# A change to a kernel

A Trainium2 kernel in Tile for eight cores. Each change is traced through the code before it is run; then its result is given, and at the end why.

## The inputs

From the reference program:

~~~python
D_MODEL = 1024
BATCH = 1
SEQ = 512
DEPTH = 2
HEAD_DIM = 64
QBLOCK = 128
N_A = 8
N_B = 8
N_B_KV = 2
WINDOW = 128
N_C = 8
N_IDX = 8
D_IDX = 32
TOPK_MAX = 256
N_D = 8
Q_LORA = 256
KV_LORA = 128
QK_NOPE = 64
QK_ROPE = 32
V_DIM = 64
ROPE_THETA = 10000.0
REL_BUCKETS = 32
REL_MAX_EXACT = 16
REL_MAX_DIST = 128
REL_SLOTS = N_B + N_C
D_FF = 4 * D_MODEL
EPS = 1e-6
EVEN_SIZES = (N_A * HEAD_DIM, N_A * HEAD_DIM, N_A * HEAD_DIM, N_A,
              N_B * HEAD_DIM, N_B_KV * HEAD_DIM, N_B_KV * HEAD_DIM)
EVEN_IN = sum(EVEN_SIZES)
EVEN_OUT = N_A * HEAD_DIM + N_B * HEAD_DIM
ODD_SIZES = (N_C * HEAD_DIM, HEAD_DIM, HEAD_DIM,
             N_IDX * D_IDX, D_IDX, N_IDX,
             Q_LORA, KV_LORA, QK_ROPE)
ODD_IN = sum(ODD_SIZES)
ODD_OUT = N_C * HEAD_DIM + N_D * V_DIM
kernel_name = "hybrid_fox_swa_dsa_mla_trunk"
_drawn_inputs = setup_float32
def setup_float32(seed: int = 0) -> dict:
    key = jax.random.key(0)
    ks = jax.random.split(key, 20)
    NE = (DEPTH + 1) // 2
    NO = DEPTH // 2
    f32 = jnp.float32
    def nrm(k, shape, fan_in):
        return jax.random.normal(k, shape, f32) * (fan_in ** -0.5)
    def gain(k, shape):
        return 1.0 + 0.02 * jax.random.normal(k, shape, f32)
    return {
        "x": jax.random.normal(ks[0], (BATCH, SEQ, D_MODEL), f32),
        "norm_mix_e": gain(ks[1], (NE, D_MODEL)),
        "w_in_e": nrm(ks[2], (NE, D_MODEL, EVEN_IN), D_MODEL),
        "b_forget": 2.0 + 0.5 * jax.random.normal(ks[3], (NE, N_A), f32),
        "sink_logits": 0.5 * jax.random.normal(ks[4], (NE, N_B), f32),
        "w_out_e": nrm(ks[5], (NE, EVEN_OUT, D_MODEL), EVEN_OUT),
        "norm_mix_o": gain(ks[6], (NO, D_MODEL)),
        "w_in_o": nrm(ks[7], (NO, D_MODEL, ODD_IN), D_MODEL),
        "norm_cq": gain(ks[8], (NO, Q_LORA)),
        "norm_ckv": gain(ks[9], (NO, KV_LORA)),
        "w_uq": nrm(ks[10], (NO, Q_LORA, N_D * (QK_NOPE + QK_ROPE)), Q_LORA),
        "w_ukv": nrm(ks[11], (NO, KV_LORA, N_D * (QK_NOPE + V_DIM)), KV_LORA),
        "w_out_o": nrm(ks[12], (NO, ODD_OUT, D_MODEL), ODD_OUT),
        "norm_mlp": gain(ks[13], (DEPTH, D_MODEL)),
        "w_mlp1": nrm(ks[14], (DEPTH, D_MODEL, D_FF), D_MODEL),
        "w_mlp2": nrm(ks[15], (DEPTH, D_FF, D_MODEL), D_FF),
        "rel_bias": 0.5 * jax.random.normal(ks[16], (REL_BUCKETS, REL_SLOTS), f32),
        "norm_final": gain(ks[17], (D_MODEL,)),
    }
def setup_float32(seed=0):
    import zlib
    import numpy as np
    out = dict(_drawn_inputs(seed))
    spreads = {}
    factors = {'norm_mix_e': 4.436,
     'sink_logits': 8.0,
     'norm_mix_o': 5.97,
     'norm_cq': 8.0,
     'norm_ckv': 8.0,
     'norm_final': 2.868}
    for name, (base, spread) in spreads.items():
        noise = np.random.default_rng([zlib.crc32(name.encode()), seed]).standard_normal(out[name].shape)
        drawn = base * np.exp(spread * noise) if base else spread * noise
        out[name] = __import__('jax').numpy.asarray(drawn.astype(out[name].dtype))
    for name, factor in factors.items():
        out[name] = (out[name] * factor).astype(out[name].dtype)
    return out
def setup_inputs():
    return {k: jnp.asarray(v).astype(jnp.bfloat16) for k, v in setup_float32(0).items()}
~~~

## The kernel

This version passes the check below. Parts that the changes do not touch are left out, as marked.

~~~python
import math
import numpy as np
import ml_dtypes
import concourse.bass as bass
from concourse import mybir
dt = mybir.dt
BF, HF, F32 = dt.bfloat16, dt.float16, dt.float32
ALU = mybir.AluOpType
ACT = mybir.ActivationFunctionType
AX = mybir.AxisListType
NB = ml_dtypes.bfloat16
NEG = -1e30
PE, ACTE, DVE, POOL = mybir.EngineType.PE, mybir.EngineType.Activation, mybir.EngineType.DVE, mybir.EngineType.Pool
G8 = [list(range(8))]
AXES = ("core_a", "core_b", "hbm")
def input_shard_spec():
    return {
        "w_mlp1": (None, None, AXES),
        "w_mlp2": (None, AXES, None),
    }
def _bucket(n):
    n = np.asarray(n)
    nf = n.astype(np.float32)
    large = 16 + (np.log(np.maximum(nf, np.float32(16.0)) / np.float32(16)) / np.float32(math.log(8.0)) * np.float32(16)).astype(np.int32)
    return np.where(n < 16, n, np.minimum(large, 31))
def _consts():
# ... lines 27 to 71 left out
    for cc in range(8):
# ... lines 73 to 81 left out
        C = np.concatenate([co, co], 0)
        S = np.concatenate([-si, si], 0)
# ... lines 84 to 88 left out
class K:
    def __init__(self, tc, ins, outs):
        self.tc, self.nc, self.ins, self.out = tc, tc.nc, ins, outs[0]
        self.n = 0
    def ps(self, dtype=F32, tag="ps"):
        self.n += 1
        return self.pp.tile([128, 512 if dtype == F32 else 1024], dtype, tag=tag, name="ps%d" % self.n)
    def t(self, pool, shape, dtype, tag=None):
        self.n += 1
        nm = "t%d" % self.n
        return pool.tile(shape, dtype, name=nm, tag=tag or nm)
    def warm(self, n, cols=512):
        if n:
            p = self.ps()
            for _ in range(n):
                self.nc.tensor.matmul(p[:, 0:cols], self.identb[:], self.warmsrc[:, 0:cols], start=True, stop=True)
    def coll(self, outs):
        return self.tc.collective(replica_groups=G8, shared_outs=outs, sems=len(outs))
    def a2a(self, cc, i, out, in_):
        inc = cc.remote_dma_broadcast_einops(out, in_, remote_sem=cc.sems[i], rearrange="R p S f -> S p R f")
        cc.wait_inc(cc.sems[i], inc, acquire=[out])
    def ag(self, cc, i, out, in_):
        inc = cc.remote_dma_broadcast_einops(out, in_, remote_sem=cc.sems[i], repeat="R p f -> S p R f")
        cc.wait_inc(cc.sems[i], inc, acquire=[out])
    def bc(self, r, nk):
        return r.unsqueeze(1).to_broadcast([r.shape[0], nk, 64])
    def gb(self, g, nk):
        return g.unsqueeze(2).to_broadcast([128, nk, 64])
    def stat_add(self, pool, st, x, n):
        nc = self.nc
        if not st:
            st += [self.ps(), 0]
        sq = self.t(pool, list(x.shape), BF)
        nc.scalar.activation(sq[:], x, ACT.Square)
        for k in range(x.shape[1]):
            nc.tensor.matmul(st[0][:, 0:64], self.onesb[:], sq[:, k, :], start=(st[1] == 0), stop=(st[1] == n - 1))
            st[1] += 1
    def stat_end(self, pool, st, dim, power=-0.5):
        nc = self.nc
        v = self.t(pool, [128, 64], F32)
        nc.scalar.activation(v[:], st[0][:, 0:64], ACT.Ln, scale=1.0 / dim, bias=self.eps[:])
        r = self.t(pool, [128, 64], F32)
        nc.scalar.activation(r[:], v[:], ACT.Exp, scale=power)
        return r
    def stat(self, pool, parts, dim, power=-0.5):
        st = []
        n = sum(x.shape[1] for x in parts)
        for x in parts:
            self.stat_add(pool, st, x, n)
        return self.stat_end(pool, st, dim, power)
    def split(self, pool, x, g, hi, lo):
        nc = self.nc
        nk = x.shape[1]
        xg = self.t(pool, [128, nk, 64], F32)
        nc.vector.tensor_tensor(xg[:], x, g, ALU.mult)
        nc.scalar.copy(hi, xg[:])
        nc.vector.tensor_sub(lo, xg[:], hi)
    def main(self):
        with self.tc.sbuf_pool(name="wt", bufs=1) as wt, self.tc.sbuf_pool(name="cst", bufs=1) as cst, \
                self.tc.psum_pool(name="pp", bufs=4) as pp:
            self.wt, self.cst, self.pp = wt, cst, pp
            self.hT = [self.t(wt, [128, 8, 128], HF) for _ in range(4)]
            with self.tc.sbuf_pool(name="ev", bufs=1) as ev:
                with self.tc.sbuf_pool(name="ea", bufs=1) as ea:
                    self.load(ea)
                    st = self.project(ea, ev)
                with self.tc.sbuf_pool(name="eb", bufs=1, reuse_waits="tile") as eb:
                    self.even(eb, *st)
            with self.tc.sbuf_pool(name="m0", bufs=1, reuse_waits="tile") as m0:
                self.x2 = self.mlp(m0, 0, self.x1)
            with self.tc.sbuf_pool(name="od", bufs=1, reuse_waits="tile") as od:
                self.odd(od)
            with self.tc.sbuf_pool(name="m1", bufs=1, reuse_waits="tile") as m1:
                x4 = self.mlp(m1, 1, self.x3)
    def load(self, ev):
        nc, wt, cst, ins = self.nc, self.wt, self.cst, self.ins
        C = _consts()
        D = {k: nc.inline_tensor(v, name="c_" + k) for k, v in C.items()}
        cvt = {"float32": F32, "float16": HF, "bfloat16": BF}
        def cload(k):
            v = C[k]
            t = self.t(cst, list(v.shape), cvt[str(v.dtype)])
            nc.sync.dma_start(out=t[:], in_=D[k][:, :])
            return t
# ... lines 173 to 183 left out
        def wseg(eng, pid, k0):
            kvh = pid // 4
            for o, off, n in ((256, pid * 64 + 1024, 64), (320, kvh * 64 + 2184, 64), (384, pid + 1536, 1), (0, pid * 64, 64),
                              (64, pid * 64 + 1544, 64), (128, pid * 64 + 512, 64), (192, kvh * 64 + 2056, 64)):
                src = bass.AP(tensor=w, offset=off + k0 * 128 * 2312, ap=[[2312, 128], [128 * 2312, 4], [1, n]])
                eng.dma_start(out=we[:, k0:k0 + 4, o:o + n], in_=src)
# ... lines 190 to 214 left out
        self.gT = self.t(cst, [128, 43], F32)
# ... lines 216 to 218 left out
        self.onesb = self.t(cst, [128, 128], BF)
# ... lines 220 to 222 left out
        self.eps = self.t(cst, [128, 1], F32)
# ... lines 224 to 228 left out
    def load2(self):
# ... lines 230 to 241 left out
        def woe(r):
            for e in range(2):
                nc.sync.dma_start(out=self.woe[64 * e:64 * e + 64, r:r + 4], in_=wo[512 * e + 64 * r:512 * e + 64 * r + 256, :].rearrange("(r p) n -> p r n", p=64))
        woe(0)
        dlc = nc.dram_tensor("bias_c", [8, 544], BF)
        dlb = nc.dram_tensor("bias_b", [1, 384], BF)
# ... lines 248 to 264 left out
        for k in range(0, 8, 2):
            nc.sync.dma_start(out=self.wio[:, k:k + 2], in_=ins["w_in_o"][0, 128 * k:128 * k + 256].rearrange("(k p) n -> p k n", p=128))
    def mlpw(self, i, gate=None):
        nc, wt, ins = self.nc, self.wt, self.ins
        self.w1[i] = self.t(wt, [128, 8, 512], BF, tag="w1")
        self.w2[i] = self.t(wt, [128, 4, 1024], BF, tag="w2")
        if gate is not None:
            nc.gpsimd.tensor_copy(self.w1[i][0:1, :, 0:1], gate)
            nc.gpsimd.tensor_copy(self.w2[i][0:1, :, 0:1], gate[:, 0:4])
        for c in range(2):
            nc.sync.dma_start(out=self.w1[i][:, 4 * c:4 * c + 4], in_=ins["w_mlp1"][i, 512 * c:512 * c + 512].rearrange("(k p) n -> p k n", p=128))
        for c in range(2):
            nc.sync.dma_start(out=self.w2[i][:, 2 * c:2 * c + 2], in_=ins["w_mlp2"][i, 256 * c:256 * c + 256].rearrange("(k p) n -> p k n", p=128))
# ... lines 278 to 280 left out
        def put(k, shape, dtype, dyn=False):
            t = self.t(cst, shape, dtype)
            nc.gpsimd.tensor_copy(t[0:1, 0:1], gate[:, 0])
            nc.sync.dma_start(out=t[:], in_=D[k][bass.ds(pid * 128, 128), :] if dyn else D[k][:, :])
            return t
# ... lines 286 to 298 left out
    def load4(self, gate):
        nc, wt, ins = self.nc, self.wt, self.ins
        self.woo = self.t(wt, [128, 8, 1024], BF, tag="wo")
        nc.gpsimd.tensor_copy(self.woo[0:1, :, 0:1], gate)
        for k in range(0, 8, 2):
            nc.sync.dma_start(out=self.woo[:, k:k + 2], in_=ins["w_out_o"][0, 128 * k:128 * k + 256].rearrange("(k p) n -> p k n", p=128))
# ... lines 305 to 318 left out
    def derive_q(self):
        nc, wt = self.nc, self.wt
        g = nc.gpsimd
        self.wq4 = self.t(wt, [128, 2, 8, 128], BF)
        uqv = self.wuq[:].rearrange("p k (h c) -> p k h c", h=8)
        for k in range(2):
            g.tensor_copy(self.wq4[:, k, :, 0:96], uqv[:, k])
            g.tensor_copy(self.wq4[:, k, :, 96:112], uqv[:, k, :, 80:96])
            g.tensor_copy(self.wq4[:, k, :, 112:128], uqv[:, k, :, 64:80])
    def derive_pe(self):
        nc = self.nc
        self.wukT = self.t(self.wt, [64, 8, 128], BF)
        self.pw = self.ps(BF, tag="ph")
        for h in range(8):
            nc.tensor.transpose(self.pw[0:64, 128 * h:128 * h + 128], self.wukv[:, h, 0:64], self.identb[:])
    def project(self, ea, ev):
# ... lines 335 to 341 left out
        def gw(k):
            nc.scalar.activation(wh[:, k, :], self.we[:, k, :], ACT.Copy, scale=ge[:, k:k + 1])
            nc.vector.scalar_tensor_tensor(wl[:, k, :], self.we[:, k, :], ge[:, k:k + 1], wh[:, k, :], ALU.mult, ALU.subtract)
# ... lines 345 to 351 left out
        pv = [self.ps(tag="ph"), self.ps(tag="ph")]
        pq, pk = self.ps(tag="ph"), self.ps(tag="ph")
        def mmv(k):
            for i, ww in enumerate((wh, wl)):
                st, sp = (k == 0 and i == 0), (k == 7 and i == 1)
                for b in range(4):
                    nc.tensor.matmul(pv[b // 2][:, 129 * (b % 2):129 * (b % 2) + 129], xT[:, k, 128 * b:128 * b + 128], ww[:, k, 256:385], start=(st and b % 2 == 0), stop=(sp and b % 2 == 1))
        def mmq(k):
            for i, ww in enumerate((wh, wl)):
                st, sp = (k == 0 and i == 0), (k == 7 and i == 1)
                nc.tensor.matmul(pq[:], ww[:, k, 0:128], xT[:, k, :], start=st, stop=sp)
                nc.tensor.matmul(pk[:], ww[:, k, 128:256], xT[:, k, :], start=st, stop=sp)
# ... lines 364 to 370 left out
        one = self.t(ev, [128, 1], F32)
# ... lines 372 to 385 left out
        Z = self.t(ev, [128, 4, 128], BF)
# ... lines 387 to 413 left out
        def mm1(o, c0, k):
            for i, ww in enumerate((wh, wl)):
                nc.tensor.matmul(o[:], ww[:, k, c0:c0 + 128], xT[:, k, :], start=False, stop=(k == 7 and i == 1))
# ... lines 417 to 427 left out
        QA, QB, KA, KB, KL = [self.t(ev, [128, 512], HF) for _ in range(5)]
# ... lines 429 to 461 left out
    def even(self, ev, vh, vl, Z, QA, QB, KA, KB, KL):
# ... lines 463 to 468 left out
        FT = self.t(ev, [128, 512], BF)
        def s1(it):
            b, isB = items[it]
            p = self.ps(tag="ph")
# ... lines 473 to 495 left out
        def s1m(it):
            p, w, n, k0, lo, bs = st[it]
            nm = self.t(ev, [128, 1], F32)
            nc.vector.tensor_reduce(nm[:], p[:, 0:w], AX.X, ALU.max, negate=True)
            P = self.t(ev, [128, 512], F32, tag="P%d" % (it % 4))
            rs = self.t(ev, [128, 1], F32)
            st[it] = (P, rs, n, k0, lo, bs)
            return lambda: nc.scalar.activation(P[:, 0:w], p[:, 0:w], ACT.Exp, bias=nm[:], accum_out=rs[:])
        def s1b(it):
            P, rs, n, k0, lo, bs = st[it]
            ri = self.t(ev, [128, 1], F32)
            nc.vector.reciprocal(ri[:], rs[:])
            Ph = self.t(ev, [128, 512], HF, tag="Ph%d" % (it % 3))
            Pl = self.t(ev, [128, 512], HF, tag="Pl%d" % (it % 3))
            nc.vector.tensor_scalar(Ph[:, 0:n], P[:, 0:n], ri[:], None, ALU.mult)
            nc.vector.scalar_tensor_tensor(Pl[:, 0:n], P[:, 0:n], ri[:], Ph[:, 0:n], ALU.mult, ALU.subtract)
            st[it] = (Ph, Pl, n, k0, lo, bs)
        def s2(it):
            Ph, Pl, n, k0, lo, bs = st[it]
            pt = self.ps(HF)
            for j, X in enumerate((Ph, Pl)):
                for kt in range(n // 128):
                    nc.tensor.transpose(pt[:, n * j + 128 * kt:n * j + 128 * kt + 128], X[:, 128 * kt:128 * kt + 128], self.identh[:])
            st[it] = (pt, n, k0, lo, bs)
        def s2e(it):
            pt, n, k0, lo, bs = st[it]
            T2 = self.t(ev, [128, 1024], HF, tag="T2%d" % (it % 3))
            nc.scalar.copy(T2[:, 0:2 * n], pt[:, 0:2 * n])
            st[it] = (T2[:, 0:n], T2[:, n:2 * n], n, k0, lo, bs)
        def s3(it):
# ... lines 526 to 538 left out
        def s4(c):
            src = po[c][:, 0:256].rearrange("p (b S i) -> p b S i", b=2, S=8)
            nc.scalar.copy(sv[:, 0, 2 * c:2 * c + 2], src)
            nc.vector.tensor_sub(sv[:, 1, 2 * c:2 * c + 2], src, sv[:, 0, 2 * c:2 * c + 2])
        rcv = self.t(self.cst, [128, 8, 2, 64], HF)
        with self.coll([rcv[:]] + [h[:] for h in self.hT]) as cc:
            on = lambda f, i: f(i) if 0 <= i < 8 else None
            with self.tc.manual_schedule(engines={PE, ACTE, DVE, POOL}):
                self.derive()
                for it in range(8 + 4):
# ... lines 549 to 556 left out
                    if it == 0:
                        nc.scalar.copy(x0[:], p0[:, 0:512].rearrange("p (k t) -> p k t", k=8))
                        nc.scalar.copy(self.gT[:], p0[:, 512:555])
                    if it < 4:
                        self.warm((3, 2, 1, 0)[it])
# ... lines 562 to 576 left out
                    if it == 4:
                        lv0 = self.t(ev, [128, 64], F32)
                        nc.scalar.activation(lv0[:], st0[0][:, 0:64], ACT.Ln, scale=1.0 / 1024, bias=1.0)
                        s0 = self.t(ev, [128, 64], F32)
                        nc.scalar.activation(s0[:], lv0[:], ACT.Exp, scale=-0.5)
                        self.si2 = self.t(self.cst, [128, 64], F32)
                        nc.scalar.activation(self.si2[:], lv0[:], ACT.Exp)
                        self.gs = self.t(ev, [128, 8, 64], F32)
                        nc.gpsimd.tensor_tensor(self.gs[:], self.gb(self.gT[:, 16:24], 8), self.bc(s0[:], 8), ALU.mult)
                        self.gs2 = self.t(self.cst, [128, 8, 64], F32)
                        nc.gpsimd.tensor_tensor(self.gs2[:], self.gb(self.gT[:, 8:16], 8), self.bc(s0[:], 8), ALU.mult)
                        self.si1 = self.t(self.cst, [128, 64], F32)
                        nc.scalar.activation(self.si1[:], lv0[:], ACT.Exp, scale=0.5)
                        self.gi = self.t(self.cst, [128, 8, 64], F32)
                        nc.gpsimd.tensor_tensor(self.gi[:], self.gb(self.gT[:, 8:16], 8), self.bc(self.si1[:], 8), ALU.mult)
                    if it == 9:
                        s4(1)
# ... lines 594 to 599 left out
                for q in range(4):
                    px = self.ps()
                    for e in range(2):
                        d = 2 * q + e
                        for r in range(8):
                            for j in range(2):
                                nc.tensor.matmul(px[:, 64 * e:64 * e + 64], self.woe[:, r, 128 * d:128 * d + 128], rcv[:, r, j, :], start=(r == 0 and j == 0), stop=(r == 7 and j == 1))
                    nc.vector.tensor_add(self.x1[q][:], px[:, 0:128].rearrange("p (k t) -> p k t", k=2), x0[:, 2 * q:2 * q + 2])
                    self.mlp_in(cc, q, self.x1[q])
                    nc.vector.tensor_mul(self.xg1[q][:], self.x1[q][:], self.gs2[:, 2 * q:2 * q + 2])
    def mlp_in(self, cc, q, x):
        hs = self.t(self.cst, [128, 2, 64], HF)
        self.nc.vector.tensor_tensor(hs[:], x[:], self.gs[:, 2 * q:2 * q + 2], ALU.mult)
        self.ag(cc, 1 + q, self.hT[q][:], hs[:].rearrange("p k t -> p (k t)"))
    def mlp(self, mp, li, x1):
        nc = self.nc
        DT = HF if li == 0 else BF
        w1, w2 = self.w1[li], self.w2[li]
        hT = [h[:].bitcast(DT).rearrange("p R (k t) -> p R k t", k=2) for h in self.hT]
        rcv = [self.t(mp, [128, 8] + ([4, 32] if li else [2, 64]), DT) for _ in range(4)]
        outs = [r[:].rearrange("p R d t -> p R (d t)") for r in rcv]
        if li == 0:
            self.al = [self.t(self.cst, [128, 8, 2, 64], HF) for _ in range(2)]
            outs += [a[:].rearrange("p R c t -> p R (c t)") for a in self.al]
        else:
            self.ya = [self.t(mp, [32, 8, 1024], BF) for _ in range(2)]
            self.identr = self.t(mp, [128, 128], dt.float32r)
            outs += [y[:] for y in self.ya]
        xn = [self.t(self.cst, [128, 2, 64], F32) for _ in range(4)]
        self.x2l = xn
        with self.coll(outs) as cc:
            if li:
                nc.gpsimd.tensor_copy(self.identr[:], self.identf)
            us = self.t(mp, [128, 4, 512], DT)
            pm = [self.ps(tag="ph") for _ in range(4)]
            with self.tc.manual_schedule(engines={PE, ACTE, DVE, POOL}):
                if li == 0:
                    xg1 = self.xg1
                    self.load3()
                    self.derive_q()
                sx = [self.t(mp, [128, 2, 64], BF) for _ in range(4)]
                for q in range(4):
                    nc.scalar.activation(sx[q][:], x1[q][:], ACT.Square)
                def up(c, m):
                    for k in range(2):
                        nc.tensor.matmul(pm[m][:], w1[:, 2 * c + k, 128 * m:128 * m + 128], hT[c][:, :, k, :], start=(c == 0 and k == 0), stop=(c == 3 and k == 1))
                for c in range(2):
                    for m in range(4):
                        up(c, m)
                for m in range(4):
# ... lines 650 to 652 left out
                    if m == 3:
                        z, l, u = [x.rearrange("p (n h t) -> p h n t", h=2, t=32 if li else 256) for x in (pm[m][:], rl[:], us[:, m, :])]
                        nc.scalar.activation(l[:, 0], z[:, 0], ACT.Relu)
                        nc.vector.tensor_scalar(l[:, 1], z[:, 1], 0.0, None, ALU.max)
                        nc.vector.tensor_mul(u[:, 0], l[:, 0], l[:, 0])
                        nc.scalar.activation(u[:, 1], l[:, 1], ACT.Square)
                    elif m % 2:
                        nc.vector.tensor_scalar(rl[:], pm[m][:], 0.0, None, ALU.max)
                        nc.scalar.activation(us[:, m, :], rl[:], ACT.Square)
                    else:
                        nc.scalar.activation(rl[:], pm[m][:], ACT.Relu)
                        nc.vector.tensor_mul(us[:, m, :], rl[:], rl[:])
                if li == 0:
                    dn = lambda p, d, m: nc.tensor.matmul(p[:], w2[:, m, 128 * d:128 * d + 128], us[:, m, :], start=(m == 0), stop=(m == 3))
                    for q in range(4):
                        snd = self.t(mp, [128, 8, 2, 64], DT)
                        pd = [self.ps() for _ in range(2)]
                        if q == 0:
# ... lines 671 to 674 left out
                            for k in range(8):
                                nc.tensor.matmul(px[:, 0:64], self.onesb[:], sx[k // 2][:, k % 2, :], start=(k == 0), stop=(k == 7))
                            R2 = self.stat_end(mp, [px], 1024, -1.0)
                            if li == 0:
                                RG = self.t(mp, [128, 8, 64], F32)
# ... lines 680 to 686 left out
                        for dd in range(2):
                            d = 2 * q + dd
                            p = pd[dd]
                            for m in range(3 if q == 0 else 0, 4):
                                dn(p, d, m)
                            pv = p[:].rearrange("p (S t) -> p S t", S=8)
                            (nc.vector.tensor_copy, nc.scalar.copy)[dd](snd[:, :, dd, :], pv)
                        self.a2a(cc, q, outs[q], snd[:].rearrange("p R d t -> p R (d t)"))
                else:
                    usv = us[:].rearrange("p m (R h t) -> p m h R t", h=2, t=32)
                    def dn(p, d, h, m, first, last):
                        nc.tensor.matmul(p[:, 256 * (d % 2):256 * (d % 2) + 256], w2[:, m, 128 * d:128 * d + 128], usv[:, m, h], start=first, stop=last)
                    sn = {}
                    def half(h, j, p, ms):
                        for e in range(2):
                            for m in ms:
                                dn(p, 2 * j + e, h, m, m == 0 and (e == 0 or len(ms) == 4), m == 3 and (e == 1 or len(ms) == 4))
                    def evac(h, j, p):
                        c = j // 2
                        if j % 2 == 0:
                            sn[h, c] = self.t(mp, [128, 8, 4, 32], BF)
                        o = sn[h, c][:, :, 2 * (j % 2):2 * (j % 2) + 2]
                        (nc.scalar.copy if j % 2 else nc.vector.tensor_copy)(o.rearrange("p S d t -> p d S t"), p[:].rearrange("p (d S t) -> p d S t", d=2, S=8))
                        if j % 2:
                            self.a2a(cc, 2 * h + c, outs[2 * h + c], sn[h, c][:].rearrange("p S d t -> p S (d t)"))
                    pd = [self.ps() for _ in range(2)]
                    for j in range(2):
                        half(0, j, pd[j], (0, 1, 2))
                    pst = self.ps()
                    for k in range(8):
                        nc.tensor.matmul(pst[:, 0:64], self.onesb[:], sx[k // 2][:, k % 2, :], start=(k == 0), stop=(k == 7))
                    R2 = self.stat_end(mp, [pst], 1024, -1.0)
                    for j in range(4):
                        if j < 2:
                            p = pd[j]
                            half(0, j, p, (3,))
                        else:
                            p = self.ps()
                            half(0, j, p, range(4))
                        evac(0, j, p)
                    self.fin_half = {}
                    ident = lambda h, c: self.fin_gather(mp, rcv[2 * h + c], R2, h, c)
                    for j in range(2):
                        p = self.ps()
                        half(1, j, p, range(4))
                        evac(1, j, p)
                    ident(0, 0)
                    p = self.ps()
                    half(1, 2, p, range(4))
                    evac(1, 2, p)
                    ident(0, 1)
                    p = self.ps()
                    half(1, 3, p, range(4))
                    evac(1, 3, p)
                    self.fin_out(mp, cc, 0)
                    ident(1, 0)
                    ident(1, 1)
                    self.fin_out(mp, cc, 1)
                    nc.gpsimd.tensor_copy(self.ya[0][0:32, 0, 0:1], self.ya[0][0:32, 0, 0:1])
                    for h in range(2):
                        ov = self.out[0].rearrange("(b R i) f -> b i R f", b=4, R=8)
                        for b in range(2):
                            (nc.sync if h else nc.scalar).dma_start(out=ov[2 * h + b], in_=self.ya[h][16 * b:16 * b + 16])
                def gm(q):
                    p = self.ps()
                    for r_ in range(8):
                        nc.tensor.matmul(p[:, 0:128], (self.identh if li == 0 else self.identb)[:], rcv[q][:, r_].rearrange("p d t -> p (d t)"), start=(r_ == 0), stop=(r_ == 7))
                    return p[:, 0:128].rearrange("p (d t) -> p d t", d=2)
                def residual(q, p):
                    tm = self.t(mp, [128, 2, 64], F32)
                    nc.vector.tensor_tensor(tm[:], p, self.bc(R2[:], 2), ALU.mult)
                    nc.vector.tensor_add(xn[q][:], tm[:], x1[q][:])
                if li == 0:
                    self.hb = hb = self.t(self.cst, [128, 2, 8, 64], HF)
                    self.pA, self.pB, self.pC = [self.ps(tag="ph") for _ in range(3)]
                    self.st = st = self.ps()
                    sq = [self.t(mp, [128, 2, 64], BF) for _ in range(4)]
                    tm = [self.t(mp, [128, 2, 64], F32) for _ in range(4)]
                    tq = [self.t(mp, [128, 2, 64], F32) for _ in range(4)]
                    xg = [self.t(mp, [128, 2, 64], F32) for _ in range(4)]
                    def lo(q, eng):
                        eng.tensor_add(xg[q][:], tq[q][:], xg1[q][:])
                        eng.tensor_sub(hb[:, 1, 2 * q:2 * q + 2], xg[q][:], hb[:, 0, 2 * q:2 * q + 2])
                    def stq(q):
                        for k in range(2):
                            nc.tensor.matmul(st[:, 0:64], self.onesb[:], sq[q][:, k, :], start=(q == 0 and k == 0), stop=(q == 3 and k == 1))
                    if True:
                        p = [gm(0), gm(1), gm(2)]
                        T_ = lambda q: nc.vector.tensor_tensor(tq[q][:], p[q], RG[:, 2 * q:2 * q + 2], ALU.mult)
                        H_ = lambda q: nc.vector.tensor_add(hb[:, 0, 2 * q:2 * q + 2], tq[q][:], xg1[q][:])
                        M_ = lambda q: nc.vector.tensor_tensor(tm[q][:], p[q], self.bc(R2[:], 2), ALU.mult)
                        def X_(q):
                            nc.vector.tensor_add(xn[q][:], tm[q][:], x1[q][:])
                            nc.scalar.activation(sq[q][:], xn[q][:], ACT.Square)
                        for f, q in ((T_, 0), (T_, 1), (H_, 0), (T_, 2), (H_, 1), (M_, 0), (H_, 2), (M_, 1), (X_, 0), (M_, 2), (X_, 1), (X_, 2)):
                            f(q)
# ... lines 783 to 805 left out
                        self.odd_c(mp, cc, pay)
            return xn
    def odd_mm(self, p, groups, ks, js=(0, 1)):
        L = [(j, k, i) for j in js for k in ks for i, (g, nj) in enumerate(groups) if j < nj]
        for j, k, i in L:
            g = groups[i][0]
            ww = self.wio[:, k, g[0]:g[1]] if isinstance(g, tuple) else g[:, k, :]
            m = ww.shape[1]
            end = ks[-1] == 7 and (j, k, i) == L[-1] and js[-1] == max(g[1] for g in groups) - 1
            self.nc.tensor.matmul(p[0:m, 64 * i:64 * i + 64], ww, self.hb[:, j, k, :], start=(k == 0 and j == 0 and i == 0), stop=end)
    def odd_A(self, q, *js):
        self.odd_mm(self.pA, ((self.wk4, 2), (self.wkrs, 1), ((512, 640), 1), ((1192, 1320), 1)), (2 * q, 2 * q + 1), js or (0, 1))
    def odd_B(self, q, *js):
        self.odd_mm(self.pB, (((640, 768), 2), ((768, 896), 2), (self.wwi, 2)), (2 * q, 2 * q + 1), js or (0, 1))
    def odd_C(self):
        self.odd_mm(self.pC, (((936, 1064), 1), ((1064, 1192), 1)), range(8), (0,))
    def odd_c(self, mp, cc, pay):
        nc = self.nc
        T = lambda shape, dtype: self.t(self.cst, shape, dtype)
# ... lines 825 to 828 left out
        R = self.R = T([128, 64], F32)
        v = self.t(mp, [128, 64], F32)
        nc.scalar.activation(v[:], self.st[:, 0:64], ACT.Ln, scale=1.0 / 1024, bias=self.eps[:])
        nc.scalar.activation(v[:], v[:], ACT.Exp, scale=-0.5)
        nc.vector.tensor_mul(R[:], v[:], self.si1[:])
        kif = self.t(mp, [128, 64], F32)
        nc.vector.tensor_tensor(kif[0:96], pA[0:96, 0:64], R[0:96], ALU.mult)
        nc.scalar.copy(pay[0][0:96, 0, :], kif[0:96])
        nc.vector.tensor_tensor(pay[0][:, 1, :], pA[:, 128:192], R[:], ALU.mult)
        nc.vector.tensor_sub(pay[0][64:96, 0, :], kif[64:96], pay[0][64:96, 0, :])
# ... lines 839 to 844 left out
        ql = T([128, 2, 64], HF)
        nc.scalar.copy(qh[:], qf[:])
        ck = self.t(mp, [128, 64], F32)
        nc.vector.tensor_tensor(ck[:], pA[:, 192:256], R[:], ALU.mult)
        nc.vector.tensor_sub(ql[:], qf[:], qh[:])
        sk = self.t(mp, [128, 64], BF)
        nc.scalar.activation(sk[:], ck[:], ACT.Square)
        self.warm(10, 128)
        ps_ = self.ps()
        for j, (sl, qq) in enumerate(((self.selh, qh), (self.sell, ql))):
            for h in range(8):
                s = 96 * (h % 4)
                nc.tensor.matmul(ps_[0:96, 64 * h:64 * h + 64], sl[:, s:s + 96], qq[:, h // 4], start=(j == 0 and h == 0), stop=(j == 1 and h == 7))
        CR = self.t(mp, [128, 2, 64], F32)
        nc.vector.tensor_tensor(CR[:], cs[:, 0:2], self.bc(R[:], 2), ALU.mult)
# ... lines 860 to 868 left out
        qi = self.qi = T([96, 4, 8, 16], HF)
        nc.scalar.copy(qi[:].rearrange("p b h i -> p h b i"), ps_[0:96, :].rearrange("p (h b i) -> p h b i", h=8, b=4))
        p = self.ps()
        nc.tensor.matmul(p[:, 0:64], self.onesb[:], sk[:], start=True, stop=True)
# ... lines 873 to 877 left out
    def odd(self, od):
        nc = self.nc
        w = self.wio
        T = lambda shape, dtype, tag=None: self.t(od, shape, dtype, tag)
        hb, R = self.hb, self.R
# ... lines 883 to 887 left out
        L = T([128, 136], F32)
# ... lines 889 to 891 left out
        with self.tc.manual_schedule(engines={PE, ACTE, DVE, POOL}):
# ... lines 893 to 937 left out
            def topk(lo, hi):
                for j in range(lo, hi):
                    topk1(j)
            def topk1(j):
                nonlocal cur
                nc.vector.max(L[:, 8 + 8 * j:16 + 8 * j], cur)
                if j < 15:
                    nc.vector.match_replace(wk[j % 2][:], L[:, 8 + 8 * j:16 + 8 * j], cur, -3e38)
                    cur = wk[j % 2][:]
# ... lines 947 to 976 left out
            pol = self.ps(tag="ph")
            def tr(P, n, pt):
                for kt in range(n // 128):
                    nc.tensor.transpose(pt[:, 128 * kt:128 * kt + 128], P[:, 128 * kt:128 * kt + 128], self.identh[:])
            def m1(b):
                n = 128 * (b + 1)
                p = self.ps()
                nc.tensor.matmul(p[:, 0:n], qab[:, b].rearrange("p h i -> p (h i)"), kvB[:, 0, 0:b + 1], start=True, stop=False)
                nc.tensor.matmul(p[:, 0:n], qrT[64:128, b].rearrange("p h i -> p (h i)"), kvB[64:128, 1, 0:b + 1], start=False, stop=False)
                nc.tensor.matmul(p[:, n - 128:n], self.identb[:], self.cd, start=False, stop=True)
                nm = T([128, 1], F32)
                nc.vector.tensor_reduce(nm[:], p[:, 0:n], AX.X, ALU.max, negate=True)
                P = T([128, 512], HF)
                nc.scalar.activation(P[:, 0:n], p[:, 0:n], ACT.Exp, bias=nm[:])
                st[b] = (P, n)
            def m2(b):
                P, n = st[b]
                pt = self.ps(HF)
                tr(P, n, pt)
                st[b] = (pt, n)
            def m3(b):
                pt, n = st[b]
                PT = T([128, 512], HF)
                nc.scalar.copy(PT[:, 0:n], pt[:, 0:n])
                st[b] = PT
            def m4(b, o, lhs):
                for kt in range(b + 1):
                    nc.tensor.matmul(o[:, 128 * b:128 * b + 128], lhs(kt), st[b][:, 128 * kt:128 * kt + 128], start=(kt == 0), stop=(kt == b))
# ... lines 1005 to 1037 left out
            hold = [self.ps(tag="ph") for _ in range(3)]
            dslot = {0: (hold[0], 0), 2: (hold[0], 128), 1: (hold[1], 0), 3: (hold[2], 0)}
            dl_ = {}
            def d1(b, first):
                n = 128 * (b + 1)
                p, o = dslot[b]
                dl_[b] = p[:, o:o + n]
                nc.tensor.matmul(dl_[b], qc[:, b].rearrange("p h i -> p (h i)"), kvA[0:64, 1, 0:b + 1], start=first, stop=False)
                nc.tensor.matmul(dl_[b], self.flip16, self.btc[:, 128 * (3 - b):512], start=False, stop=False)
# ... lines 1047 to 1069 left out
            for b in (3, 0, 2, 1):
                n = 128 * (b + 1)
                p = dl_[b]
                n0 = min(n, 256)
                nc.tensor.matmul(p[:, 0:n0], em[:, b, 0, :], msk[:, 0:n0], start=False, stop=(n == n0 and b != 0))
                if n > 256:
                    nc.tensor.matmul(p[:, 256:n], em[:, b, 1, :], msk[:, 0:n - 256], start=False, stop=True)
            px = []
            pxo = lambda d: px[min(d // 2, 2)][:, 64 * (d if d < 2 else d - 2 if d < 4 else d - 4):][:, 0:64]
            def share(k):
                if not px:
                    px.extend(self.ps(tag="ph") for _ in range(3))
                for d in range(8):
                    nc.tensor.matmul(pxo(d), self.woo[:, k, 128 * d:128 * d + 128], oo[:, k, :], start=(k == 4 and d in (0, 2, 4)), stop=False)
            pos = {3: (self.ps(), 0), 2: (self.ps(), 0)}
            def c1(b):
                n = 128 * (b + 1)
                nm = T([128, 1], F32)
                nc.vector.tensor_reduce(nm[:], dl_[b], AX.X, ALU.max, negate=True)
                P = T([128, 512], HF)
                rs = T([128, 1], F32)
                nc.scalar.activation(P[:, 0:n], dl_[b], ACT.Exp, bias=nm[:], accum_out=rs[:] if b < 2 else None)
                st[b] = (P, n, rs)
            def c1b(b):
                P, n, rs = st[b]
                nc.vector.reciprocal(rs[:], rs[:])
                Pn = T([128, 512], HF)
                nc.vector.tensor_scalar(Pn[:, 0:n], P[:, 0:n], rs[:], None, ALU.mult)
                st[b] = (Pn, n, rs)
            def c2(b):
                P, n, rs = st[b]
                pt = self.ps(HF)
                tr(P, n, pt)
                st[b] = (pt, n)
            def c2e(b):
                pt, n = st[b]
                PT = T([128, 512], HF)
                (nc.vector.tensor_copy if b in (3, 0) else nc.scalar.copy)(PT[:, 0:n], pt[:, 0:n])
                st[b] = PT
            def c3(b):
                PTv = st[b][:].rearrange("p (kt h e i) -> p kt e h i", kt=4, h=4, e=2)
                if 1 not in pos and b < 2:
                    o = self.ps(tag="ph")
                    pos[0], pos[1] = (o, 0), (o, 64)
                o, c0 = pos[b]
                for c, lhs in ((c0, lambda kt: vct[:, kt, :]), (128, lambda kt: self.onesb[:, 0:64]))[0:2 if b >= 2 else 1]:
                    for e in range(2):
                        for kt in range(b + 1):
                            nc.tensor.matmul(o[64 * e:64 * e + 64, c:c + 64], lhs(kt), PTv[:, kt, e], start=(kt == 0), stop=(kt == b))
            def c4(b):
                o, c = pos[b]
                if b < 2:
                    nc.vector.tensor_copy(oo[:, 0:4, 0:32].rearrange("p h (b i) -> p h b i", b=2), o[:, 0:128].rearrange("p (b h i) -> p h b i", b=2, h=4))
                    return
                rc = T([128, 64], F32)
                nc.scalar.activation(rc[:], o[:, 128:192], ACT.Ln)
                nc.scalar.activation(rc[:], rc[:], ACT.Exp, scale=-1.0)
                v = lambda x: x.rearrange("p (h i) -> p h i", h=4)
                nc.vector.tensor_tensor(oo[:, 0:4, 16 * b:16 * b + 16], v(o[:, c:c + 64]), v(rc[:]), ALU.mult)
# ... lines 1129 to 1139 left out
            for h in range(8):
                lo = 64 * (h % 2)
                nc.tensor.matmul(pod[lo:lo + 64, 64 * (h // 2):64 * (h // 2) + 64], self.wukv[:, h, 64:128], ol[:, h, :], start=True, stop=True)
            c1b(0)
            c2(1)
            c3(3)
            nc.scalar.copy(oo[:, 4:8, :], pod[:, 0:256].rearrange("p (h t) -> p h t", h=4))
            c2(0)
            c3(2)
# ... lines 1149 to 1159 left out
        with self.coll([h[:] for h in self.hT]) as cc:
            self.x3a = self.t(self.cst, [128, 8, 64], F32)
            self.x3 = [self.x3a[:, 2 * q:2 * q + 2] for q in range(4)]
            hs = [self.t(self.cst, [128, 2, 64], BF) for _ in range(4)]
            with self.tc.manual_schedule(engines={PE, ACTE, DVE, POOL}):
                for d in range(8):
                    for k in range(4):
                        nc.tensor.matmul(pxo(d), self.woo[:, k, 128 * d:128 * d + 128], oo[:, k, :], start=False, stop=(d in (1, 3, 7) and k == 3))
                self.warm(18, 128)
                for q in range(4):
                    for e in range(2):
                        d = 2 * q + e
                        nc.vector.scalar_tensor_tensor(hs[q][:, e], pxo(d), self.gT[:, 24 + d:25 + d], x2g[q][:, e], ALU.mult, ALU.add)
                    self.ag(cc, q, self.hT[q][:], hs[q][:].rearrange("p k t -> p (k t)").bitcast(HF))
                for q in range(4):
                    nc.vector.tensor_add(self.x3[q][:], px[min(q, 2)][:, 128 * (q == 3):128 * (q == 3) + 128].rearrange("p (k t) -> p k t", k=2), self.x2[q][:])
    def fin_gather(self, mp, rcv, R2, h, c):
        nc = self.nc
        ts = slice(32 * h, 32 * h + 32)
        p = self.ps()
        for r in range(8):
            nc.tensor.matmul(p[:, 0:128], self.identb[:], rcv[:, r].rearrange("p d t -> p (d t)"), start=(r == 0), stop=(r == 7))
        tm = self.t(mp, [128, 4, 32], F32)
        xn = self.t(mp, [128, 4, 32], F32)
        xf = self.t(mp, [128, 4, 32], dt.float32r)
        sq = self.t(mp, [128, 4, 32], BF)
        nc.vector.tensor_tensor(tm[:], p[:, 0:128].rearrange("p (d t) -> p d t", d=4), R2[:, ts].unsqueeze(1).to_broadcast([128, 4, 32]), ALU.mult)
        nc.vector.tensor_add(xn[:], tm[:], self.x3a[:, 4 * c:4 * c + 4, ts])
        nc.scalar.activation(sq[:], xn[:], ACT.Square)
        nc.vector.tensor_tensor(xf[:], xn[:], self.gT[:, 32 + 4 * c:36 + 4 * c].unsqueeze(2).to_broadcast([128, 4, 32]), ALU.mult)
        self.fin_half[h, c] = (sq, xf)
    def fin_out(self, mp, cc, h):
        nc = self.nc
        ps_ = self.ps()
        pt = [self.ps(tag="ph") for _ in range(2)]
        for c in range(2):
            sq, xf = self.fin_half[h, c]
            for d in range(4):
                nc.tensor.matmul(ps_[0:32, 0:1], sq[:, d], self.onesb[:, 0:1], start=(c == 0 and d == 0), stop=(c == 1 and d == 3))
            for d in range(4):
                nc.tensor.matmul(pt[c][0:32, 128 * d:128 * d + 128], xf[:, d], self.identr[:], start=True, stop=True)
        r = self.t(mp, [32, 1], F32)
        nc.scalar.activation(r[:], ps_[0:32, 0:1], ACT.Ln, scale=1.0 / 1024, bias=self.eps[0:32])
        nc.scalar.activation(r[:], r[:], ACT.Exp, scale=-0.5)
        yt = self.t(mp, [32, 1024], BF)
        nc.vector.tensor_scalar(yt[:, 0:512], pt[0][0:32, :], r[:], None, ALU.mult)
        nc.scalar.activation(yt[:, 512:1024], pt[1][0:32, :], ACT.Copy, scale=r[:])
        self.ag(cc, 4 + h, self.ya[h][:], yt[:])
def kernel(tc, ins, outs):
    K(tc, ins, outs).main()
~~~

## The check

Each version is built for the chip and then run in the instruction-level simulator with its race detector on. The run must end, and the outputs must be finite and agree with the reference within bounds. A version can fail by a data race, a semaphore race, a deadlock, NaN or inf, wrong values, a read of memory that it has not written, or a refusal by the build. The simulator fills memory that was never written with NaN and refuses most reads of bytes that still belong to an earlier tile. Tile gives a tile its slot at its first write; tiles of one tag take their slots in the order in which the code first writes them, while other ready work may be reordered; a deadlock over slots is found when the kernel is built.

## Change 1, to the kernel above

~~~diff
--- before.py
+++ after.py
@@ -622,7 +622,7 @@
             self.al = [self.t(self.cst, [128, 8, 2, 64], HF) for _ in range(2)]
             outs += [a[:].rearrange("p R c t -> p R (c t)") for a in self.al]
         else:
-            self.ya = [self.t(mp, [32, 8, 1024], BF) for _ in range(2)]
+            self.ya = [self.t(mp, [128, 8, 256], BF) for _ in range(2)]
             self.identr = self.t(mp, [128, 128], dt.float32r)
             outs += [y[:] for y in self.ya]
         xn = [self.t(self.cst, [128, 2, 64], F32) for _ in range(4)]
@@ -706,7 +706,12 @@
                         if j % 2 == 0:
                             sn[h, c] = self.t(mp, [128, 8, 4, 32], BF)
                         o = sn[h, c][:, :, 2 * (j % 2):2 * (j % 2) + 2]
-                        (nc.scalar.copy if j % 2 else nc.vector.tensor_copy)(o.rearrange("p S d t -> p d S t"), p[:].rearrange("p (d S t) -> p d S t", d=2, S=8))
+                        ov, pv = o.rearrange("p S d t -> p d S t"), p[:].rearrange("p (d S t) -> p d S t", d=2, S=8)
+                        if (h, j) == (1, 3):
+                            nc.scalar.copy(ov[:, 0], pv[:, 0])
+                            nc.vector.tensor_copy(ov[:, 1], pv[:, 1])
+                        else:
+                            (nc.scalar.copy if j % 2 else nc.vector.tensor_copy)(ov, pv)
                         if j % 2:
                             self.a2a(cc, 2 * h + c, outs[2 * h + c], sn[h, c][:].rearrange("p S d t -> p S (d t)"))
                     pd = [self.ps() for _ in range(2)]
@@ -742,11 +747,11 @@
                     ident(1, 0)
                     ident(1, 1)
                     self.fin_out(mp, cc, 1)
-                    nc.gpsimd.tensor_copy(self.ya[0][0:32, 0, 0:1], self.ya[0][0:32, 0, 0:1])
+                    nc.gpsimd.tensor_copy(self.ya[0][:, 0, 0:1], self.ya[0][:, 0, 0:1])
                     for h in range(2):
-                        ov = self.out[0].rearrange("(b R i) f -> b i R f", b=4, R=8)
+                        ov = self.out[0].rearrange("(b R i) (j f) -> b (i j) R f", b=4, R=8, j=4)
                         for b in range(2):
-                            (nc.sync if h else nc.scalar).dma_start(out=ov[2 * h + b], in_=self.ya[h][16 * b:16 * b + 16])
+                            (nc.sync if h else nc.scalar).dma_start(out=ov[2 * h + b], in_=self.ya[h][64 * b:64 * b + 64])
                 def gm(q):
                     p = self.ps()
                     for r_ in range(8):
@@ -1181,29 +1186,29 @@
             nc.tensor.matmul(p[:, 0:128], self.identb[:], rcv[:, r].rearrange("p d t -> p (d t)"), start=(r == 0), stop=(r == 7))
         tm = self.t(mp, [128, 4, 32], F32)
         xn = self.t(mp, [128, 4, 32], F32)
-        xf = self.t(mp, [128, 4, 32], dt.float32r)
-        sq = self.t(mp, [128, 4, 32], BF)
+        if c == 0:
+            self.fin_half[h] = (self.t(mp, [128, 8, 32], BF), self.t(mp, [128, 8, 32], dt.float32r))
+        sq, xf = [x[:, 4 * c:4 * c + 4] for x in self.fin_half[h]]
         nc.vector.tensor_tensor(tm[:], p[:, 0:128].rearrange("p (d t) -> p d t", d=4), R2[:, ts].unsqueeze(1).to_broadcast([128, 4, 32]), ALU.mult)
         nc.vector.tensor_add(xn[:], tm[:], self.x3a[:, 4 * c:4 * c + 4, ts])
-        nc.scalar.activation(sq[:], xn[:], ACT.Square)
-        nc.vector.tensor_tensor(xf[:], xn[:], self.gT[:, 32 + 4 * c:36 + 4 * c].unsqueeze(2).to_broadcast([128, 4, 32]), ALU.mult)
-        self.fin_half[h, c] = (sq, xf)
+        nc.scalar.activation(sq, xn[:], ACT.Square)
+        nc.vector.tensor_tensor(xf, xn[:], self.gT[:, 32 + 4 * c:36 + 4 * c].unsqueeze(2).to_broadcast([128, 4, 32]), ALU.mult)
     def fin_out(self, mp, cc, h):
         nc = self.nc
         ps_ = self.ps()
-        pt = [self.ps(tag="ph") for _ in range(2)]
-        for c in range(2):
-            sq, xf = self.fin_half[h, c]
-            for d in range(4):
-                nc.tensor.matmul(ps_[0:32, 0:1], sq[:, d], self.onesb[:, 0:1], start=(c == 0 and d == 0), stop=(c == 1 and d == 3))
-            for d in range(4):
-                nc.tensor.matmul(pt[c][0:32, 128 * d:128 * d + 128], xf[:, d], self.identr[:], start=True, stop=True)
-        r = self.t(mp, [32, 1], F32)
-        nc.scalar.activation(r[:], ps_[0:32, 0:1], ACT.Ln, scale=1.0 / 1024, bias=self.eps[0:32])
+        pt = self.ps(tag="ph")
+        sq, xf = self.fin_half[h]
+        for d in range(8):
+            nc.tensor.matmul(ps_[:, 0:1], sq[:, d].unsqueeze(2).to_broadcast([128, 32, 4]), self.onesb[:, 0:1], start=(d == 0), stop=(d == 7))
+        xv = xf[:].rearrange("p (j e) t -> p e t j", e=2)
+        for e in range(2):
+            nc.tensor.matmul(pt[:, 128 * e:128 * e + 128], xv[:, e], self.identr[:], start=(e == 0), stop=(e == 1))
+        r = self.t(mp, [128, 1], F32)
+        nc.scalar.activation(r[:], ps_[:, 0:1], ACT.Ln, scale=1.0 / 1024, bias=self.eps[:])
         nc.scalar.activation(r[:], r[:], ACT.Exp, scale=-0.5)
-        yt = self.t(mp, [32, 1024], BF)
-        nc.vector.tensor_scalar(yt[:, 0:512], pt[0][0:32, :], r[:], None, ALU.mult)
-        nc.scalar.activation(yt[:, 512:1024], pt[1][0:32, :], ACT.Copy, scale=r[:])
+        yt = self.t(mp, [128, 256], BF)
+        nc.vector.tensor_scalar(yt[:, 0:128], pt[:, 0:128], r[:], None, ALU.mult)
+        nc.scalar.activation(yt[:, 128:256], pt[:, 128:256], ACT.Copy, scale=r[:])
         self.ag(cc, 4 + h, self.ya[h][:], yt[:])
 def kernel(tc, ins, outs):
     K(tc, ins, outs).main()
~~~

### Trace

1. The hunks, in order.
 - `self.ya`: two BF tiles go from [32, 8, 1024] to [128, 8, 256]; pool `m1`, shared outs 4 and 5 of the collective.
 - `evac`: for (h, j) == (1, 3) the single scalar copy becomes one scalar and one vector copy, out of one PSUM bank into `sn[1, 1]`.
 - End of `mlp`: the Pool self-copy covers 128 partitions; the output view splits features as (j f), j=4; the DMA source takes 64 partitions.
 - `fin_gather`: `sq` and `xf` become halves of one [128, 8, 32] pair per h, kept as `fin_half[h]`.
 - `fin_out`: 128-partition statistic through a broadcast stationary operand; two float32r matmuls into one bank instead of eight into two; `r` [128, 1], `yt` [128, 256].

2. Do the `ya` shapes fit the broadcast? `self.ag(cc, 4 + h, self.ya[h][:], yt[:])` uses `repeat="R p f -> S p R f"`: input [128, 256], output [128, 8, 256]. The calls on `hT` have the same form, [128, 128] into [128, 8, 128]. Both tiles are still in `outs += [y[:] for y in self.ya]`, and indices 4 and 5 follow the four `rcv`, so semaphores 4 and 5 are unchanged. Bytes per partition drop from 16384 to 4096 per tile. The shapes agree, and space shrinks.

3. `evac(1, 3, p)`: is the view right? j%2 = 1, so `o = sn[1,1][:, :, 2:4]`, shape [128, 8, 2, 32]; `ov` is [128, 2, 8, 32]. `pv` is 512 columns as (2, 8, 32). `ov[:, 0]` and `pv[:, 0]` are both [128, 8, 32]. d=0 lands at sn index 2 and d=1 at index 3, as one copy did. `sn[1,1]` was created at j=2, and `evac(1, 2)` writes indices 0 and 1. All four are written before the `a2a` reads them. The names `ov` and `pv` are locals of `evac`, so the later outer `ov` does not interfere.

4. Can the two copies collide in the bank? The Trainium skill's PSUM page says ScalarE and VectorE reading one bank and quadrant at once raises a collision even on disjoint columns. Tile, however, orders a pair of engines on one bank of one tensor, and both copies name the same `p`. The m == 3 branch, `nc.scalar.activation(l[:, 0], z[:, 0], ACT.Relu)` followed by the vector `tensor_scalar` on `z[:, 1]`, draws on the same tracking. Manual scheduling fixes engine order, while semaphores remain Tile's, so the accesses are serialised. The SBUF writes are disjoint, and the send depends on both.

5. `fin_gather` calls: `ident(0,0)`, `ident(0,1)`, `fin_out(0)`, `ident(1,0)`, `ident(1,1)`, `fin_out(1)`. Is each pair made before use? c == 0 comes first for each h, and creates the tiles under key h. c=0 writes indices 0:4, c=1 writes 4:8. `sq` and `xf` are already access patterns, so dropping `[:]` in the activation and tensor_tensor is right. `fin_out` reads the tiles themselves, all 8 indices written. Nothing unwritten is read.

6. Statistic: `sq[:, d].unsqueeze(2).to_broadcast([128, 32, 4])` has free steps [1, 32], [0, 4], so stationary column 4t+j holds token t. Output partition 4t+j gets the sum over 128 features of `sq[:, d, t]`; d=0 starts, d=7 stops, giving all 1024 features. `onesb[:, 0:1]` is the moving operand, K=128. Output rows 0-127 of `ps_` are covered, so the Ln over 128 partitions reads written PSUM; `self.eps[:]` is [128, 1].

7. Is a repeated step-0 stationary operand legal? dim 0 still steps one partition, and later dims are element steps, which the SBUF page permits. The fast-weight-load entry on the TensorE page gives a column-step range from -1023 to 1024, which contains 0. How that path treats two free dims the Trainium skill does not say; no printed rule refuses it. This leaves some build risk rather than a fault.

8. Transpose: `xf[:].rearrange("p (j e) t -> p e t j", e=2)` gives d = 2j+e. `xv[:, e]` is [128, 32, 4], steps 1 and 64 elements; column 4t+j. First trip e=0: pt[4t+j, f] = xf[f, 2j, t]. Last, e=1: pt[4t+j, 128+f] = xf[f, 2j+1, t]. Feature 128(2j+e)+f equals 256j + (128e+f), so column 128e+f of row 4t+j is feature 256j plus the column. Middle example: t=17, j=2 is row 70, features 512-767.

9. PSUM bits: e=0 has `start`, which clears the whole 2 KiB bank on all four quadrants and writes columns 0-127. e=1 has no start; columns 128-255 have clear bits, so it overwrites. TensorE matmuls complete in program order. Stale data cannot be added. The 256 fp32 columns use 1 KiB of the bank. `identr` is still written from `identf` by Pool before use, and `xf` is still float32r on both sides.

10. Two engines now read one bank: vector `pt[:, 0:128]` and scalar `pt[:, 128:256]`, where separate banks were read before. It is one tile, so the bank tracking of step 4 orders them. `yt` columns 0:128 and 128:256 fill all 256, with scale `r[:]` [128, 1] matching. Slots: one `ph` tile per call instead of two, so the four-slot ring has less demand; no new hold appears.

11. Output: `"(b R i) (j f) -> b (i j) R f"` on [512, 1024] gives b=4, R=8, i=16, j=4, f=256. Steps of i and j are 1024 and 256; 4*256 = 1024, so (i j) merges to 64 rows of step 256. For h=1, b=1: source partitions 64-127 are t = 16 + i, row 64+4i+j; destination `ov[3]`. Sizes [64, 8, 256] match on both sides. Token order is the old one (t = 16b+i). The DRAM regions of the four stores are disjoint.

12. Pool self-copy `self.ya[0][:, 0, 0:1]` reads received data from core rows 0-127, all written by the broadcast, after `wait_inc(..., acquire=[out])`. The two scalar-queue stores of `ya[0]` follow it by Tile's dependency. `ya[1]` keeps its own acquire. No wait was removed.

13. Weighing: layout, written bits, shapes and waits agree from `xf` to the output. The riskiest new access is the multi-dim stationary operand with step 0; its arithmetic is closed by `to_broadcast([128, 32, 4])` matching the (t j) column order, leaving only an unseen builder rule. The shared bank in `fin_out` is closed by Tile's same-bank ordering. The forecast is that the version passes.

Verdict before the run: it passes the check (chance of passing: 80 in 100).

### Result

The version was refused by the build.

~~~text
AssertionError: matmul: the stationary operand (lhsT) lowers to [[256, 128], [1, 32], [0, 4]], which must be a [K, M] pattern with exactly one free dimension (got 3 dims including the partition dim); slice or rearrange lhsT so its free dims merge (the compiler back end: "RHS AP can only have one free dimension")
~~~

## Trying a fix

Step 7 left this as a builder risk: `sq[:, d].unsqueeze(2).to_broadcast([128, 32, 4])` is the refused lhsT, with free pairs [1, 32] and [0, 4]. Step 8's `xv[:, e]` has the same slip, with pairs [1, 32] and [64, 4]. Both need their 128 columns stored as one run in `fin_gather`.

~~~diff
--- before.py
+++ after.py
@@ -1188,10 +1188,14 @@
         xn = self.t(mp, [128, 4, 32], F32)
         if c == 0:
-            self.fin_half[h] = (self.t(mp, [128, 8, 32], BF), self.t(mp, [128, 8, 32], dt.float32r))
-        sq, xf = [x[:, 4 * c:4 * c + 4] for x in self.fin_half[h]]
+            self.fin_half[h] = (self.t(mp, [128, 8, 128], BF), self.t(mp, [128, 2, 128], dt.float32r))
+        sq, xf = self.fin_half[h]
         nc.vector.tensor_tensor(tm[:], p[:, 0:128].rearrange("p (d t) -> p d t", d=4), R2[:, ts].unsqueeze(1).to_broadcast([128, 4, 32]), ALU.mult)
         nc.vector.tensor_add(xn[:], tm[:], self.x3a[:, 4 * c:4 * c + 4, ts])
-        nc.scalar.activation(sq, xn[:], ACT.Square)
-        nc.vector.tensor_tensor(xf, xn[:], self.gT[:, 32 + 4 * c:36 + 4 * c].unsqueeze(2).to_broadcast([128, 4, 32]), ALU.mult)
+        nc.scalar.activation(sq[:, 4 * c:4 * c + 4].rearrange("p d (t j) -> p (d t) j", j=4), xn[:].rearrange("p d t -> p (d t)").unsqueeze(2).to_broadcast([128, 128, 4]), ACT.Square)
+        xe = xn[:].rearrange("p (j e) t -> p e j t", e=2)
+        ge = self.gT[:, 32 + 4 * c:36 + 4 * c].rearrange("p (j e) -> p e j", e=2)
+        for e in range(2):
+            xo = xf[:, e].rearrange("p (t j) -> p j t", j=4)
+            nc.vector.tensor_tensor(xo[:, 2 * c:2 * c + 2], xe[:, e], ge[:, e].unsqueeze(2).to_broadcast([128, 2, 32]), ALU.mult)
     def fin_out(self, mp, cc, h):
         nc = self.nc
@@ -1200,8 +1204,7 @@
         sq, xf = self.fin_half[h]
         for d in range(8):
-            nc.tensor.matmul(ps_[:, 0:1], sq[:, d].unsqueeze(2).to_broadcast([128, 32, 4]), self.onesb[:, 0:1], start=(d == 0), stop=(d == 7))
-        xv = xf[:].rearrange("p (j e) t -> p e t j", e=2)
+            nc.tensor.matmul(ps_[:, 0:1], sq[:, d], self.onesb[:, 0:1], start=(d == 0), stop=(d == 7))
         for e in range(2):
-            nc.tensor.matmul(pt[:, 128 * e:128 * e + 128], xv[:, e], self.identr[:], start=(e == 0), stop=(e == 1))
+            nc.tensor.matmul(pt[:, 128 * e:128 * e + 128], xf[:, e], self.identr[:], start=(e == 0), stop=(e == 1))
         r = self.t(mp, [128, 1], F32)
         nc.scalar.activation(r[:], ps_[:, 0:1], ACT.Ln, scale=1.0 / 1024, bias=self.eps[:])
~~~

Both stationary operands become [128, 128] slices with one free step of 1, and column 4t+j keeps its meaning. The two `c` calls and two `e` writes fill every element. `sq` grows to 2048 bytes per partition for each h, far below the 24576 bytes saved on `ya`. The remaining risk is the activation's step-0 input or another build rule hidden by the first refusal, which weighs lightly. Chance of passing: 86 in 100.

The patched version passed the check.

The run confirms that the patched version builds and passes; it was not run on a chip. That `xv[:, e]` alone would be refused was never run. The patch cures the fault and keeps the 128-partition layout. It gives up the repeat inside the matmul: the Square now writes 512 elements per partition instead of 128, and the gain product is two vector instructions per call.

## Why change 1 failed

Here, the two free dims of each operand merge only when the outer step equals the inner step times the inner count. For `sq[:, d]` with its broadcast that needs 1 = 0 * 4, and for `xv[:, e]` 1 = 64 * 4; neither holds. The limit of one free dimension on lhsT comes from the message. Before the change `sq[:, d]` and `xf[:, d]` were single runs of 32 columns, which kept these lines legal.

On a chip. The build refuses this version, so no program exists and nothing reaches a chip.

The trace in hindsight. Step 7 went wrong. Step 6 had written the free steps correctly; step 7 accepted them because "dim 0 still steps one partition, and later dims are element steps" and 0 lies in the fast-weight-load column-step range. That range presumes one column step, and two free dims that do not merge have none. The step raised the question of two free dims and left it as build risk.

Step 8 wrote "steps 1 and 64 elements" for `xv[:, e]` and checked only the feature arithmetic, not whether that operand merges.

The printed code hinted at the limit. Stationary operands are merged first in `qab[:, b].rearrange("p h i -> p (h i)")` and `qc[:, b].rearrange("p h i -> p (h i)")`, while the moving operand `usv[:, m, h]` keeps two free dims that do not merge.

Step 13's closing of "the riskiest new access" therefore proved layout, not legality. The patched version keeps the column order that steps 6 and 8 worked out, and it passes.

To carry over. When a change hands matmul a stationary operand with more than one free dimension, whether by a broadcast, a permutation or a slice, write its [step, count] pairs and check that the free dims merge into one (for counts above 1 and nonzero steps: outer step = inner step * inner count). If they do not, the builder refuses it in a matmul without `perf_mode=DoubleRow`, however correct the column order is.
